# A change to a kernel

A Trainium2 kernel in Tile. Each change is traced through the code before it is run; then its result is given, and at the end why.

## The inputs

From the reference program:

~~~python
D_MODEL = 1024
BATCH = 1
SEQ = 1024
DEPTH = 2
N_Q_A = 8
N_KV_A = 2
HEAD_DIM_A = 64
W_A = N_Q_A * HEAD_DIM_A
W_KV_A = N_KV_A * HEAD_DIM_A
WINDOW = 128
BLOCK = 128
N_HEADS_B = 4
HEAD_DIM_B = 128
W_B = N_HEADS_B * HEAD_DIM_B
N_HEADS_C = 4
DK_C = 128
DV_C = 256
WK_C = N_HEADS_C * DK_C
WV_C = N_HEADS_C * DV_C
GATE_RANK = 16
GATE_TEMP = 16.0
N_MEM = 256
N_HEADS_M = 4
HEAD_DIM_M = 128
W_M = N_HEADS_M * HEAD_DIM_M
CHUNK = 16
EPS = 1e-6
MASK_VALUE = -1e30
MIN_GATE = 1e-30
N_EVEN = (DEPTH + 1) // 2
N_ODD = DEPTH // 2
EVEN_SIZES = (W_A, W_KV_A, W_KV_A, W_A, W_B, W_B, W_B, W_B, W_B, W_M, W_M)
ODD_SIZES = (WK_C, WK_C, WV_C, WV_C, GATE_RANK, GATE_RANK, W_M, W_M)
EVEN_IN = sum(EVEN_SIZES)
ODD_IN = sum(ODD_SIZES)
MIX_EVEN = W_A + W_B + W_M
MIX_ODD = WV_C + W_M
kernel_name = "hybrid_bidir_swa_hgrn2_gla_mem"
_drawn_inputs = setup_inputs
def setup_inputs(seed: int = 0) -> dict:
    key = jax.random.key(seed)
    ks = jax.random.split(key, 18)
    nrm = lambda k, shape, scale: jax.random.normal(k, shape, jnp.float32) * scale
    return {
        "x": nrm(ks[0], (BATCH, SEQ, D_MODEL), 1.0),
        "mem": nrm(ks[1], (BATCH, N_MEM, D_MODEL), 1.0),
        "norm_even": 1.0 + nrm(ks[2], (N_EVEN, D_MODEL), 0.02),
        "w_in_even": nrm(ks[3], (N_EVEN, D_MODEL, EVEN_IN), D_MODEL ** -0.5),
        "sink": nrm(ks[4], (N_EVEN, N_Q_A), 0.5),
        "lb_param": nrm(ks[5], (N_EVEN, 2, W_B), 0.5),
        "hgrn_norm": 1.0 + nrm(ks[6], (N_EVEN, W_B), 0.02),
        "w_out_even": nrm(ks[7], (N_EVEN, MIX_EVEN, D_MODEL), MIX_EVEN ** -0.5),
        "norm_odd": 1.0 + nrm(ks[8], (N_ODD, D_MODEL), 0.02),
        "w_in_odd": nrm(ks[9], (N_ODD, D_MODEL, ODD_IN), D_MODEL ** -0.5),
        "w_gate_up": nrm(ks[10], (N_ODD, 2, GATE_RANK, WK_C), GATE_RANK ** -0.5),
        "b_gate": nrm(ks[11], (N_ODD, 2, WK_C), 0.1),
        "gla_norm": 1.0 + nrm(ks[12], (N_ODD, WV_C), 0.02),
        "w_out_odd": nrm(ks[13], (N_ODD, MIX_ODD, D_MODEL), MIX_ODD ** -0.5),
        "mem_norm": 1.0 + nrm(ks[14], (D_MODEL,), 0.02),
        "w_mem_kv": nrm(ks[15], (DEPTH, D_MODEL, 2 * W_M), D_MODEL ** -0.5),
        "final_norm": 1.0 + nrm(ks[16], (D_MODEL,), 0.02),
    }
def setup_inputs(seed=0):
    import zlib
    import numpy as np
    out = dict(_drawn_inputs(seed))
    spreads = {}
    factors = {'norm_even': 4.539,
     'sink': 8.0,
     'hgrn_norm': 6.768,
     'norm_odd': 3.461,
     'b_gate': 3.184,
     'gla_norm': 6.894,
     'mem_norm': 8.0,
     'final_norm': 2.858}
    for name, (base, spread) in spreads.items():
        noise = np.random.default_rng([zlib.crc32(name.encode()), seed]).standard_normal(out[name].shape)
        drawn = base * np.exp(spread * noise) if base else spread * noise
        out[name] = __import__('jax').numpy.asarray(drawn.astype(out[name].dtype))
    for name, factor in factors.items():
        out[name] = (out[name] * factor).astype(out[name].dtype)
    return out
~~~

## The kernel

This version passes the check below. Parts that the changes do not touch are left out, as marked.

~~~python
import math
from contextlib import ExitStack
import concourse.bass as bass
import concourse.tile as tile
from concourse import mybir
from concourse.masks import make_identity
from concourse._compat import with_exitstack
F32 = mybir.dt.float32
F32R = mybir.dt.float32r
I32 = mybir.dt.int32
AF = mybir.ActivationFunctionType
ALU = mybir.AluOpType
AX = mybir.AxisListType
PSUM = bass.MemoryType.PSUM
P = 128
D = 1024
SEQ = 1024
NT = SEQ // P
KT = D // P
EPS = 1e-6
NMEM = 256
MASK = -1e30
def sub(a, off, dims):
    return bass.AP(tensor=a.tensor, offset=a.offset + off, ap=[a.ap[0]] + [list(d) for d in dims])
def f32(a):
    return a.bitcast(F32)
@with_exitstack
def tile_kernel(ctx, tc, x, mem, norm_even, w_in_even, sink, lb_param, hgrn_norm, w_out_even,
# ... lines 29 to 32 left out
    w_in = [w_in_even[0], w_in_odd[0]]
    w_out = [w_out_even[0], w_out_odd[0]]
    cp = ctx.enter_context(tc.tile_pool(name="cp", bufs=1))
    sb = ctx.enter_context(tc.tile_pool(name="sb", bufs=1))
    pp = ctx.enter_context(tc.tile_pool(name="pp", bufs=1, space=PSUM))
    dp = ctx.enter_context(tc.tile_pool(name="dp", bufs=1, space=bass.MemoryType.DRAM))
    BUFS = dict(hT=4, wr=2, wh=3, wl=3, big=2, t8=3, i4=4, s4=4, ms=3, xi=2, t2=3, sf=4, sm=7, sm5=2, tsm=2)
    PTAG = dict(mm="mm", lv="lv", at="at", so="so", u="lv", kt="at")
    PBUFS = dict(mm=2, lv=2, at=2, so=2)
    n_ = [0]
    def st(shape, tag, dt=F32):
        n_[0] += 1
        return sb.tile(shape, dt, tag=tag, name=f"{tag}_{n_[0]}", bufs=BUFS[tag])
    def pt(tag, shape=(P, 512)):
        n_[0] += 1
        tag = PTAG[tag]
        return pp.tile(list(shape), F32, tag=tag, name=f"p{tag}_{n_[0]}", bufs=PBUFS[tag])
    ident = cp.tile([P, P], F32, name="ident", tag="ident")
    make_identity(nc, ident)
    NV = 52
    vrow = st([NV, P], "t2")
    V_NE, V_NO, V_MN, V_HN, V_GN, V_LB, V_BG = 0, 8, 16, 24, 28, 36, 44
    for off, src, n in ((V_NE, norm_even[0], 8), (V_NO, norm_odd[0], 8), (V_MN, mem_norm, 8),
                        (V_HN, hgrn_norm[0], 4), (V_GN, gla_norm[0], 8)):
# ... lines 57 to 61 left out
    vec = cp.tile([P, NV], F32, name="vec", tag="vec")
    nc.vector.tensor_copy(vec, vps)
    lbv = vec[:, V_LB:V_LB + 8]
    lbt = cp.tile([P, 4, 8], F32, name="lbt", tag="lbt")
# ... lines 66 to 69 left out
    nc.vector.reciprocal(lbx, lbe)
    nc.vector.tensor_tensor(lbe, lbe, lbx, ALU.mult)
    nc.vector.tensor_tensor(lblo, lbe, lbe, ALU.subtract)
    nc.vector.tensor_scalar(lb1, lblo, -1.0, 1.0, ALU.mult, ALU.add)
    mi = cp.tile([P, 2, 32], I32, name="mi", tag="mi")
    nc.gpsimd.iota(mi[:, 0, :], pattern=[[0, 32]], base=0, channel_multiplier=1)
    nc.gpsimd.iota(mi[:, 1, :], pattern=[[1, 32]], base=0, channel_multiplier=0)
    nc.vector.tensor_tensor(mi[:, 0, :], mi[:, 0, :], mi[:, 1, :], ALU.bitwise_xor)
    nc.vector.tensor_scalar(mi[:, 0, :], mi[:, 0, :], 31, None, ALU.bitwise_and)
    masks = {}
    for w in (16, 8, 4, 2, 1):
        m = cp.tile([P, 32], I32, name=f"mask{w}", tag=f"mask{w}")
        if w < 16:
            nc.vector.tensor_scalar(mi[:, 1, :], mi[:, 0, :], float(w), None, ALU.is_ge)
            nc.vector.tensor_scalar(m, mi[:, 0, :], float(2 * w), None, ALU.is_lt)
            nc.vector.tensor_tensor(m, m, mi[:, 1, :], ALU.mult)
        else:
            nc.vector.tensor_scalar(m, mi[:, 0, :], float(w), None, ALU.is_lt)
        masks[w] = m
    qsc = cp.tile([P, 4], F32, name="qsc", tag="qsc")
    nsl = cp.tile([P, 8], F32, name="nsl", tag="nsl")
    skr = cp.tile([P, 8], F32, name="skr", tag="skr")
    sks = cp.tile([P, 8], F32, name="sks", tag="sks")
    nc.gpsimd.dma_start(skr, sink[0:1, :].to_broadcast([P, 8]) if hasattr(sink, "to_broadcast") else sink[0].partition_broadcast(P))
    for h in range(8):
        g, kv = h % 4, h // 4
        nc.gpsimd.memset(qsc[64 * kv:64 * kv + 64, g:g + 1], 0.125 * 2.0 ** (h + 1))
        nc.gpsimd.memset(nsl[:, h:h + 1], -(2.0 ** -(h + 1)))
        nc.vector.tensor_scalar(sks[:, h:h + 1], skr[:, h:h + 1], 2.0 ** (h + 1), None, ALU.mult)
    def rsqrt(ss, n, scale):
        w = st([P, 3, 8], "sm")
        a, y, t = (w[:, i, :n] for i in range(3))
        nc.vector.tensor_scalar(a, ss, scale, EPS, ALU.mult, ALU.add)
        ti = t.bitcast(I32)
        nc.vector.tensor_scalar(ti, a.bitcast(I32), 1, None, ALU.logical_shift_right)
        nc.vector.tensor_scalar(y.bitcast(I32), ti, -1, 0x5F3759DF, ALU.mult, ALU.add)
        for _ in range(3):
            nc.vector.tensor_tensor(t, y, y, ALU.mult)
            nc.vector.scalar_tensor_tensor(t, t, -0.5, a, ALU.mult, ALU.mult)
            nc.vector.scalar_tensor_tensor(y, t, 1.5, y, ALU.add, ALU.mult)
        return y
    def load(dst, src):
        return tc.keep_in_program_order(nc.sync.dma_start(dst, src))
    def half(th):
        return slice(th * 512, th * 512 + 512)
    def split_w(raw, hi, lo):
        nc.scalar.copy(hi, raw)
        nc.vector.tensor_tensor(lo, raw, f32(hi), ALU.subtract)
    def load_fm(w, cols):
        n = sum(c[1] for c in cols)
        raw = st([P, KT, n], "wr")
        o = 0
        for c0, m in cols:
            load(raw[:, :, o:o + m], w[:, c0:c0 + m].rearrange("(k p) c -> p k c", p=P))
            o += m
        hi, lo = st([P, KT, n], "wh", F32R), st([P, KT, n], "wl", F32R)
        split_w(raw, hi, lo)
        return hi, lo, n
    def load_tm(w, c0, n=256):
        r = []
        for kh in range(2):
            raw = st([P, KT // 2, n], "wr")
            load(raw, w[kh * 512:kh * 512 + 512, c0:c0 + n].rearrange("(k p) c -> p k c", p=P))
            hi, lo = st([P, KT // 2, n], "wh", F32R), st([P, KT // 2, n], "wl", F32R)
            split_w(raw, hi, lo)
            r.append((hi, lo))
        return r
    def mm3(ps, items):
        last = len(items) - 1
        for i, (ah, al, bh, bl) in enumerate(items):
            nc.tensor.matmul(ps, ah, bh, start=(i == 0), stop=False)
            nc.tensor.matmul(ps, ah, bl, start=False, stop=False)
            nc.tensor.matmul(ps, al, bh, start=False, stop=(i == last))
    class Unit:
        def __init__(self, load, run):
            self.load, self.run = load, run
    def then(run):
        return Unit(None, run)
    def proj_fm(w, cols, hT, cb):
        box = []
        def run():
            hi, lo, n = box[0]
            for th in range(len(hT)):
                hh, hl = hT[th]
                ps = pt("mm")[:n, :hh.shape[-1]]
                mm3(ps, [(hi[:, k, :], lo[:, k, :], hh[:, k, :], hl[:, k, :]) for k in range(KT)])
                with tc.high_priority():
                    cb(th, ps)
        return Unit(lambda: box.append(load_fm(w, cols)), run)
    def proj_tm(w, c0, hT, cb, n=256, nt=NT):
        box = []
        def run(t0):
            r = box[0]
            for t in range(t0, min(t0 + 4, nt)):
                ps = pt("mm")[:, :n]
                hh, hl = hT[t // 4]
                ts = slice((t % 4) * P, (t % 4) * P + P)
                mm3(ps, [(hh[:, k, ts], hl[:, k, ts], r[k // 4][0][:, k % 4, :], r[k // 4][1][:, k % 4, :])
                         for k in range(KT)])
                with tc.high_priority():
                    cb(t, ps)
        yield Unit(lambda: box.append(load_tm(w, c0, n)), lambda: run(0))
        if nt > 4:
            yield then(lambda: run(4))
    def norm_T(tiles, gv, hh, hl):
        n = len(tiles)
        ss = st([P, 8], "sm")
        xn = []
        for i, xt in enumerate(tiles):
            if i % 2 == 0:
                x2 = st([P, 2, D], "t8")
            xn.append(x2[:, i % 2, :])
            nc.scalar.activation(xn[i], xt, AF.Square, accum_out=ss[:, i:i + 1])
        y = rsqrt(ss[:, :n], n, 1.0 / D)
        for i, xt in enumerate(tiles):
            nc.vector.tensor_scalar(xn[i], xt, y[:, i:i + 1], None, ALU.mult)
        for k in range(KT):
            ps = pt("so")
            for i in range(n):
                nc.tensor.transpose(ps[:, i * P:(i + 1) * P], xn[i][:, k * P:(k + 1) * P], ident)
            pv = ps[:, :n * P]
            g = vec[:, gv + k:gv + k + 1]
            nc.scalar.activation(hh[:, k, :], pv, AF.Identity, scale=g)
            nc.vector.scalar_tensor_tensor(hl[:, k, :], pv, g, f32(hh[:, k, :]), ALU.mult, ALU.subtract)
    def new_hT(l):
        return [tuple(st([P, KT, 512], "hT", F32R) for i in range(2)) for th in range(2)]
    N = SEQ
    def scan(X, f, q, cq, kf, kb, ksum, V, dv, done):
        KF, QB, QF, KB = range(4)
# ... lines 199 to 207 left out
        lv = pt("lv", (P, 256))
        ks = ksum()
# ... lines 210 to 220 left out
        AT = None
# ... lines 222 to 268 left out
        AT = st([P, NT, P], "s4")
# ... lines 270 to 276 left out
        def keysT(sl, g):
            ps = pt("kt")
            for i in range(4):
                c = 4 * g + i
                nc.tensor.transpose(ps[:, i * P:(i + 1) * P], X[:, sl, c * P:(c + 1) * P], ident)
            kT = st([P, 4, P], "t2")
            nc.scalar.copy(kT.rearrange("p c t -> p (c t)"), ps)
            return kT
        nsb = 1024 // dv
        SB = [st([P, nsb, dv], "s4") for _ in range(NT // nsb)]
        def Sb(c):
            return SB[c // nsb][:, c % nsb, :]
        kT = None
        for c in range(NT - 1, 0, -1):
            if c % 4 == 3:
                kT = keysT(KB, c // 4)
            u = pt("u")
            nc.tensor.matmul(u[:, :dv], kT[:, c % 4, :], V(c), start=True, stop=True)
            if c == NT - 1:
                nc.vector.tensor_copy(Sb(c - 1), u[:, :dv])
            else:
                nc.vector.scalar_tensor_tensor(Sb(c - 1), Sb(c), T2[:, 1, c:c + 1], u[:, :dv],
                                               ALU.mult, ALU.add)
        yield
        Sf = None
        no = 512 // dv
        kT = ps = None
        for c in range(NT):
            g, i = c // 4, c % 4
            if i == 0:
                kT = keysT(KF, g)
            if c % no == 0:
                ob = st([P, no, dv], "t2")
                ss = st([P, 8], "sm")
            cs = slice(c * P, (c + 1) * P)
            po = pt("so")
            ops = [(AT[:, c, :], V(c))]
            if c > 0:
                ops.append((X[:, QF, cs], Sf))
            if c < NT - 1:
                ops.append((X[:, QB, cs], Sb(c)))
            for j, (a, b) in enumerate(ops):
                nc.tensor.matmul(po[:, :dv], a, b, start=(j == 0), stop=(j == len(ops) - 1))
            if c < NT - 1:
                u = pt("u")
                nc.tensor.matmul(u[:, :dv], kT[:, i, :], V(c), start=True, stop=True)
                S2 = st([P, dv], "sf")
                if c == 0:
                    nc.vector.tensor_copy(S2, u[:, :dv])
                else:
                    nc.vector.scalar_tensor_tensor(S2, Sf, T2[:, 0, c:c + 1], u[:, :dv], ALU.mult, ALU.add)
                Sf = S2
            oi = c % no
            nc.scalar.activation(ob[:, oi, :], po[:, :dv], AF.Square, accum_out=ss[:, oi:oi + 1])
            nc.scalar.copy(ob[:, oi, :], po[:, :dv])
            if oi == no - 1:
                y = rsqrt(ss[:, :no], no, 1.0 / dv)
                for n in range(no):
                    nc.vector.tensor_scalar(ob[:, n, :], ob[:, n, :], y[:, n:n + 1], None, ALU.mult)
                for j in range(dv // P):
                    ps = pt("kt", (P, no * P))
                    for n in range(no):
                        nc.tensor.transpose(ps[:, n * P:(n + 1) * P], ob[:, n, j * P:(j + 1) * P], ident)
                    done(j, slice((c + 1 - no) * P, (c + 1) * P), ps)
            if c % 2 == 1:
                yield
    def mem_norm_T():
        tiles = []
        for i in range(2):
            mt = st([P, D], "i4")
            load(mt, mem[i * P:(i + 1) * P, :])
            tiles.append(mt)
        mT = st([P, 2, KT, NMEM], "big", F32R)
        norm_T(tiles, V_MN, mT[:, 0], mT[:, 1])
        return mT[:, 0], mT[:, 1]
    def mem_kv(l, mT):
        kvt = st([P, 2, N], "t8")
        for h in range(4):
            yield proj_fm(w_mem_kv[l], [(h * P, P)], [mT],
                          lambda th, ps, h=h: nc.scalar.copy(kvt[:, 0, h * NMEM:(h + 1) * NMEM], ps))
        for j in range(2):
            yield from proj_tm(w_mem_kv[l], 512 + 256 * j, [mT], lambda t, ps, j=j: nc.scalar.copy(
                kvt[:, 1, t * 512 + 256 * j:t * 512 + 256 * j + 256], ps), nt=2)
        yield then(lambda: nc.gpsimd.dma_start(kv_dram[l], kvt))
    def mem_attn(h, qT, kT, vv, dst):
        for th in range(2):
            PT = [st([P, 512], "t2") for _ in range(2)]
            pst = [pt("at") for _ in range(2)]
            for hf in range(2):
                s2 = pt("lv", (P, 2, NMEM))
                for i in range(2):
                    t = 4 * th + 2 * hf + i
                    nc.tensor.matmul(s2[:, i, :], qT[:, t * P:(t + 1) * P], kT[:, h, :], start=True, stop=True)
                nm = st([P, 3, 2], "sm")
                nc.vector.tensor_reduce(nm[:, 0, :], s2, AX.X, ALU.max, negate=True)
                pr = st([P, 2, NMEM], "t2")
                for i in range(2):
                    nc.scalar.activation(pr[:, i, :], s2[:, i, :], AF.Exp, bias=nm[:, 0, i:i + 1],
                                         accum_out=nm[:, 1, i:i + 1])
                nc.vector.reciprocal(nm[:, 2, :], nm[:, 1, :])
                for i in range(2):
                    nc.vector.tensor_scalar(pr[:, i, :], pr[:, i, :], nm[:, 2, i:i + 1], None, ALU.mult)
                for i in range(2):
                    for b in range(2):
                        c0 = (2 * hf + i) * P
                        nc.tensor.transpose(pst[b][:, c0:c0 + P], pr[:, i, b * P:(b + 1) * P], ident)
            nc.scalar.copy(PT[0], pst[0])
            nc.vector.tensor_copy(PT[1], pst[1])
            po = pt("so")
            for b in range(2):
                nc.tensor.matmul(po, vv[:, b, h * P:(h + 1) * P], PT[b], start=(b == 0), stop=(b == 1))
            nc.vector.tensor_copy(dst[:, half(th)], po)
            yield
    def win_bias():
        db = st([P, 384], "t2")
        di = st([P, 384], "t2", I32)
        dm = st([P, 384], "t2")
        nc.gpsimd.iota(di, pattern=[[-1, 384]], base=128, channel_multiplier=1)
        nc.vector.tensor_copy(db, di)
        nc.vector.tensor_scalar(dm, db, -1.0, None, ALU.mult)
        nc.vector.tensor_tensor(db, db, dm, ALU.min)
        nc.vector.tensor_scalar(dm, db, -128.0, MASK, ALU.is_lt, ALU.mult)
        nc.vector.tensor_tensor(db, db, dm, ALU.add)
        return db
    def win_attn(qA, kT, va, dst):
        db = win_bias()
        for qt in range(NT):
            b0, b1 = max(qt - 1, 0), min(qt + 1, NT - 1)
            nk = (b1 - b0 + 1) * P
            d0 = (b0 - qt + 1) * P
            qs = slice(qt * P, (qt + 1) * P)
            sm = st([P, 5, 8], "sm5")
            mx, sums, bia, es, ri = (sm[:, i, :] for i in range(5))
            prs = []
            for kv in range(2):
                ks = slice(64 * kv, 64 * kv + 64)
                pr = [st([P, 2, 384], "s4") for _ in range(2)]
                pr = [pr[g // 2][:, g % 2, :] for g in range(4)]
                prs.append(pr)
                for g in range(4):
                    h = 4 * kv + g
                    s = pt("lv")
                    nc.tensor.matmul(s[:, :nk], qA[g][ks, qs], kT[ks, b0 * P:b0 * P + nk], start=True, stop=True)
                    nc.vector.tensor_tensor_reduce(out=pr[g][:, :nk], in0=s[:, :nk], in1=db[:, d0:d0 + nk], scale=1.0,
                                                   scalar=sks[:, h:h + 1], op0=ALU.add, op1=ALU.max,
                                                   accum_out=mx[:, h:h + 1])
                hs = slice(4 * kv, 4 * kv + 4)
                nc.vector.tensor_tensor(bia[:, hs], mx[:, hs], nsl[:, hs], ALU.mult)
                nc.vector.tensor_tensor(es[:, hs], bia[:, hs], skr[:, hs], ALU.add)
                nc.scalar.activation(es[:, hs], es[:, hs], AF.Exp)
                for g in range(4):
                    h = 4 * kv + g
                    nc.scalar.activation(pr[g][:, :nk], pr[g][:, :nk], AF.Exp, bias=bia[:, h:h + 1],
                                         scale=2.0 ** -(h + 1), accum_out=sums[:, h:h + 1])
                nc.vector.tensor_tensor(ri[:, hs], sums[:, hs], es[:, hs], ALU.add)
                nc.vector.reciprocal(ri[:, hs], ri[:, hs])
                for g in range(4):
                    h = 4 * kv + g
                    nc.vector.tensor_scalar(pr[g][:, :nk], pr[g][:, :nk], ri[:, h:h + 1], None, ALU.mult)
            po = pt("so")
            nb = b1 - b0 + 1
            for kv in range(2):
                for b in range(nb):
                    ps = pt("at")
                    for g in range(4):
                        nc.tensor.transpose(ps[:, g * P:(g + 1) * P], prs[kv][g][:, b * P:(b + 1) * P], ident)
                    PT = st([P, 512], "t2")
                    (nc.scalar.copy if b != 1 else nc.vector.tensor_copy)(PT, ps)
                    nc.tensor.matmul(po[64 * kv:64 * kv + 64, :], va[:, b0 + b, 64 * kv:64 * kv + 64], PT,
                                     start=(b == 0), stop=(b == nb - 1))
            nc.vector.tensor_copy(dst[:, :, qs], po.rearrange("p (g t) -> p g t", g=4))
            yield
    def split_mix(mixes, t):
        ml = []
        for mx in mixes:
            for kh in range(2):
                src = mx[:, 2 * kh:2 * kh + 2, t * P:(t + 1) * P]
                ms = st([P, 2, 2, P], "ms", F32R)
                nc.scalar.copy(ms[:, 0], src)
                nc.vector.tensor_tensor(ms[:, 1], src, f32(ms[:, 0]), ALU.subtract)
                ml.append(ms)
        return ml
    def group_out(load_rows, mix, yout):
        ws = []
        def load_w(nh):
            r = []
            for kh in range(2):
                raw = st([P, 2, 512], "wr")
                load_rows(raw, kh, nh)
                hi, lo = st([P, 2, 512], "wh", F32R), st([P, 2, 512], "wl", F32R)
                split_w(raw, hi, lo)
                r.append((hi, lo))
            ws.append(r)
        def run(nh, t0):
            r = ws[nh]
            for t in range(t0, t0 + 2):
                ml = split_mix([mix], t)
                ps = pt("mm")
                mm3(ps, [(ml[k // 2][:, 0, k % 2, :], ml[k // 2][:, 1, k % 2, :], r[k // 2][0][:, k % 2, :],
                          r[k // 2][1][:, k % 2, :]) for k in range(4)])
                yt = st([P, 512], "xi")
                with tc.high_priority():
                    nc.scalar.copy(yt, ps)
                nc.gpsimd.dma_start(yout(t)[:, nh * 512:nh * 512 + 512], yt)
        loads = {(0, 0): 0, (0, 4): 1}
        for nh in range(2):
            for t0 in range(0, NT, 2):
                w = loads.get((nh, t0))
                yield Unit(None if w is None else lambda w=w: load_w(w), lambda nh=nh, t0=t0: run(nh, t0))
    def last_out(load_rows, mixes, xin, yin, finish):
        tiles = []
# ... lines 488 to 508 left out
    def x_dram(name):
        xs = [dp.tile([P, D], F32, name=f"{name}_{t}", tag=f"{name}_{t}") for t in range(NT)]
        return lambda t: xs[t]
    side = []
# ... lines 513 to 526 left out
    def until(n):
        while done_[0] < n and side_step():
            pass
    def chain(*gs):
        for g in gs:
            yield from g
    def weave(main, k):
        ready = []
        def flush():
            while ready:
                u = ready.pop(0)
                u.run()
                for _ in range(k):
                    side_step()
        for u in main:
            if isinstance(u, int):
                flush()
                until(u)
                continue
            if u.load is not None:
                u.load()
            flush()
            ready.append(u)
        flush()
    def rows_plain(l, r0):
        def fn(raw, kh, nh):
            a = r0 + kh * 256
            load(raw, w_out[l][a:a + 256, nh * 512:nh * 512 + 512].rearrange("(k p) c -> p k c", p=P))
        return fn
    def rows_win(raw, kh, nh):
        for kv in range(2):
            a = 256 * kv + 128 * kh
            load(raw[64 * kv:64 * kv + 64, :, :],
                 w_out[0][a:a + 128, nh * 512:nh * 512 + 512].rearrange("(k p) c -> p k c", p=64))
    def x_tile(t):
        return x[t * P:(t + 1) * P, :]
    def x_norm(hT):
        for th in range(2):
            tiles = []
            for i in range(4):
                xt = st([P, D], "i4")
                load(xt, x_tile(4 * th + i))
                tiles.append(xt)
            norm_T(tiles, V_NE, *hT[th])
            yield
    def gate(l, cols, hT, mix, j):
        def cb(th, ps):
            tmp = st([P, 512], "t2")
            nc.scalar.activation(tmp, ps, AF.Silu)
            ds = mix[0][:, j, half(th)]
            nc.vector.tensor_tensor(ds, ds, tmp, ALU.mult)
        return proj_fm(w_in[l], cols, hT, cb)
    def m_queries(l, hT, c_q, mix):
        kvt = st([P, 2, N], "t8")
        load(kvt, kv_dram[l])
        kT = kvt[:, 0, :].rearrange("p (h s) -> p h s", h=4)
        vv = kvt[:, 1, :].rearrange("p (t c) -> p t c", t=2)
        def attn(h, q):
            if mix[0] is None:
                mix[0] = mix_tile()
            yield from mem_attn(h, q, kT, vv, mix[0][:, h, :])
        for hp in range(2):
            qT = st([P, 2, N], "t8")
            for j in range(2):
                h = 2 * hp + j
                yield proj_fm(w_in[l], [(c_q + h * P, P)], hT, lambda th, ps, q=qT, j=j: nc.scalar.mul(
                    q[:, j, half(th)], ps, 128.0 ** -0.5))
                yield then(lambda h=h, q=qT[:, j, :]: side.append(attn(h, q)))
    def mix_tile():
        return st([P, 4, N], "big")
    O_QA, O_KA, O_GA, O_QB, O_ZF, O_ZB, O_IB, O_GB, O_QM, O_GM = (
        0, 512, 768, 1280, 1792, 2304, 2816, 3328, 3840, 4352)
    W0 = w_in[0]
    hT = new_hT(0)
    kv_dram = [dp.tile([P, 2, N], F32, name=f"kv{l}", tag=f"kv{l}") for l in range(2)]
    mT = mem_norm_T()
    xg = x_norm(hT)
    def start():
        for l in range(2):
            yield then(lambda: next(xg))
            yield from mem_kv(l, mT)
    mixA, mixB, mixM = [None], [None], [None]
    XB = [None]
    def b_head(h, V):
        q, f = st([P, N], "i4"), st([P, 2, N], "t8")
        kr = [st([P, N], "i4") for _ in range(2)]
        yield proj_fm(W0, [(O_QB + h * P, P)], hT, lambda th, ps: nc.scalar.activation(q[:, half(th)], ps, AF.Silu))
        for d, o in ((0, O_ZF), (1, O_ZB)):
            def cb(th, ps, d=d):
                lo, l1 = lblo[:, 4 * d + h:4 * d + h + 1], lb1[:, 4 * d + h:4 * d + h + 1]
                fs = f[:, d, half(th)]
                nc.scalar.activation(fs, ps, AF.Sigmoid)
                nc.scalar.activation(kr[d][:, half(th)], ps, AF.Sigmoid, scale=-1.0)
                nc.vector.tensor_scalar(fs, fs, l1, lo, ALU.mult, ALU.add)
                nc.vector.tensor_scalar(fs, fs, 1e-30, None, ALU.max)
            yield proj_fm(W0, [(o + h * P, P)], hT, cb)
        def fill(d):
            l1 = lb1[:, 4 * d + h:4 * d + h + 1]
            return lambda dst: nc.vector.tensor_scalar(dst, kr[d], l1, None, ALU.mult)
        def ksum():
            k = st([P, N], "s4")
            nc.vector.tensor_tensor(k, XB[0][:, 0, :], XB[0][:, 3, :], ALU.add)
            return k
        def done(j_, cs, ps):
            if mixB[0] is None:
                mixB[0] = mix_tile()
            nc.scalar.activation(mixB[0][:, h, cs], ps, AF.Identity, scale=vec[:, V_HN + h:V_HN + h + 1])
        def go():
            if XB[0] is None:
                XB[0] = st([P, 4, N], "big")
            side.append(scan(XB[0], f, q, 1.0, fill(0), fill(1), ksum, V, P, done))
        yield then(go)
    def even_main():
        for pair in range(2):
            Vt = st([P, NT, 256], "t8")
            yield from proj_tm(W0, O_IB + 256 * pair, hT, lambda t, ps, Vt=Vt: nc.vector.tensor_copy(Vt[:, t, :], ps))
            for j in range(2):
                yield from b_head(2 * pair + j, lambda c, j=j, Vt=Vt: Vt[:, c, 128 * j:128 * j + 128])
        yield 2
        for h in range(2):
            yield gate(0, [(O_GB + h * P, P)], hT, mixB, h)
        kva = st([P, 2, N], "t8")
        kT, va = kva[:, 0, :], kva[:, 1, :].rearrange("p (t c) -> p t c", c=P)
        kps = [None]
        def kv_cb(t, ps):
            nc.scalar.copy(va[:, t, :], ps[:, P:2 * P])
            if t % 4 == 0:
                kps[0] = st([P, 4, P], "t2")
            nc.scalar.copy(kps[0][:, t % 4, :], ps[:, 0:P])
            if t % 4 == 3:
                pk = pt("so")
                for i in range(4):
                    nc.tensor.transpose(pk[:, i * P:(i + 1) * P], kps[0][:, i, :], ident)
                nc.vector.tensor_copy(kT[:, half(t // 4)], pk)
        yield from proj_tm(W0, O_KA, hT, kv_cb)
        qA = []
        for g in range(4):
            qA.append(st([P, N], "i4"))
            yield proj_fm(W0, [(O_QA + g * 64, 64), (O_QA + 256 + g * 64, 64)], hT,
                          lambda th, ps, g=g: nc.scalar.activation(qA[g][:, half(th)], ps, AF.Identity,
                                                                   scale=qsc[:, g:g + 1]))
        yield 4
        for h in range(2, 4):
            yield gate(0, [(O_GB + h * P, P)], hT, mixB, h)
        mixA[0] = mix_tile()
        side.append(win_attn(qA, kT, va, mixA[0]))
        x1 = x_dram("x1")
        yield from group_out(rows_plain(0, 512), mixB[0], x1)
        yield from m_queries(0, hT, O_QM, mixM)
        yield 5
        for g in range(4):
            yield gate(0, [(O_GA + g * 64, 64), (O_GA + 256 + g * 64, 64)], hT, mixA, g)
        for h in range(4):
            yield 6 + h
            yield gate(0, [(O_GM + h * P, P)], hT, mixM, h)
        def finish(t, nh, tiles):
            if nh == 1:
                nc.gpsimd.dma_start(x2(t), tiles[t])
            if nh == 1 and t % 4 == 3:
                th = t // 4
                hT1.append((st([P, KT, 512], "hT", F32R), st([P, KT, 512], "hT", F32R)))
                norm_T(tiles[4 * th:4 * th + 4], V_NO, *hT1[th])
        yield then(lambda: last_out([rows_win, rows_plain(0, 1024)], [mixA[0], mixM[0]], x_tile, x1, finish))
    hT1 = []
    x2 = x_dram("x2")
    weave(chain(start(), even_main()), 3)
    O_QC, O_KC, O_VC, O_GC, O_R, O_QM1, O_GM1 = 0, 512, 1024, 2048, 3072, 3104, 3616
    W1 = w_in[1]
    wgr, wg = st([32, 2, 512], "s4"), st([P, 2, 512], "i4", F32R)
    nc.gpsimd.memset(wgr, 0.0)
    for d in range(2):
        nc.gpsimd.dma_start(wgr[16 * d:16 * d + 16, d, :], w_gate_up[0, d])
# ... lines 699 to 704 left out
        raw, wr = st([P, KT, 32], "t2"), st([P, KT, 64], "t2", F32R)
        def ld():
            load(raw, W1[:, O_R:O_R + 32].rearrange("(k p) c -> p k c", p=P))
            nc.scalar.copy(wr[:, :, 0:32], raw)
            nc.vector.tensor_tensor(wr[:, :, 32:64], raw, f32(wr[:, :, 0:32]), ALU.subtract)
# ... lines 710 to 722 left out
    XC = [None]
    mixC = [[None], [None]]
    mixM1 = [None]
    def c_head(h):
# ... lines 727 to 749 left out
        yield from proj_tm(W1, O_VC + 256 * h, hT1, lambda t, ps: nc.vector.tensor_copy(Vt[:, t, :], ps))
        def done(j, cs, ps):
            mix = mixC[h // 2]
            if mix[0] is None:
                mix[0] = mix_tile()
            gn = vec[:, V_GN + 2 * h + j:V_GN + 2 * h + j + 1]
            nc.scalar.activation(mix[0][:, 2 * (h % 2) + j, cs], ps, AF.Identity, scale=gn)
        def go():
            if XC[0] is None:
                XC[0] = st([P, 4, N], "big")
            side.append(scan(XC[0], f, q, 0.5, lambda dst: nc.scalar.copy(dst, k), lambda dst: nc.scalar.copy(dst, k),
                             lambda: k, lambda c: Vt[:, c, :], 256, done))
        yield then(go)
    n0 = done_[0] + (cur[0] is not None) + len(side)
    def c_gates(h):
        for j in range(2):
            yield gate(1, [(O_GC + h * 256 + j * P, P)], hT1, mixC[h // 2], 2 * (h % 2) + j)
# ... lines 767 to 787 left out
        def finish(t, nh, tiles):
            xt, hs = tiles[t], half(nh)
            if nh == 0:
                junk = st([P, 512], "t2")
                nc.scalar.activation(junk, xt[:, hs], AF.Square, accum_out=sq[0][:, 0, t:t + 1])
                return
            xn = st([P, D], "t8")
            nc.scalar.activation(xn[:, hs], xt[:, hs], AF.Square, accum_out=sq[1][:, 0, t:t + 1])
            nc.vector.tensor_tensor(sq[1][:, 1, t:t + 1], sq[0][:, 0, t:t + 1], sq[1][:, 0, t:t + 1], ALU.add)
            y = rsqrt(sq[1][:, 1, t:t + 1], 1, 1.0 / D)
            for i in range(2):
                hs = half(i)
                nc.vector.scalar_tensor_tensor(xn[:, hs], xt[:, hs], y[:, 0:1], fn[:, hs], ALU.mult, ALU.mult)
                nc.sync.dma_start(out[t * P:(t + 1) * P, hs], xn[:, hs])
        yield then(lambda: last_out([rows_plain(1, 512), rows_plain(1, 1024)], [mixC[1][0], mixM1[0]], x2, x3, finish))
    weave(odd_main(), 3)
_INS = ['x', 'mem', 'norm_even', 'w_in_even', 'sink', 'lb_param', 'hgrn_norm', 'w_out_even', 'norm_odd', 'w_in_odd',
        'w_gate_up', 'b_gate', 'gla_norm', 'w_out_odd', 'mem_norm', 'w_mem_kv', 'final_norm']
_OUTS = [((1, 1024, 1024), 'float32')]
def kernel(**inputs):
# ... lines 808 to 814 left out
    for name in _INS:
        a = _np.ascontiguousarray(inputs[name])
        arrays[f"in_{name}_dram"] = a
        args.append(nc.dram_tensor(f"in_{name}_dram", a.shape, _mybir.dt.from_np(a.dtype), kind="ExternalInput").ap())
    for i, (shape, dtype) in enumerate(_OUTS):
        dt = _mybir.dt.from_np(_np.dtype(dtype))
        args.append(nc.dram_tensor(f"out_{i}_dram", shape, dt, kind="ExternalOutput").ap())
# ... lines 822 to 826 left out
~~~

## The check

Each version is built for the chip and then run in the instruction-level simulator with its race detector on. The run must end, and the outputs must be finite and agree with the reference within bounds. A version can fail by a data race, a semaphore race, a deadlock, NaN or inf, wrong values, a read of memory that it has not written, or a refusal by the build. The simulator fills memory that was never written with NaN and refuses most reads of bytes that still belong to an earlier tile. Tile gives a tile its slot at its first write; tiles of one tag take their slots in the order in which the code first writes them, while other ready work may be reordered; a deadlock over slots is found when the kernel is built.

## Change 1, to the kernel above

~~~diff
--- before.py
+++ after.py
@@ -86,14 +86,11 @@
         else:
             nc.vector.tensor_scalar(m, mi[:, 0, :], float(w), None, ALU.is_lt)
         masks[w] = m
-    qsc = cp.tile([P, 4], F32, name="qsc", tag="qsc")
     nsl = cp.tile([P, 8], F32, name="nsl", tag="nsl")
     skr = cp.tile([P, 8], F32, name="skr", tag="skr")
     sks = cp.tile([P, 8], F32, name="sks", tag="sks")
     nc.gpsimd.dma_start(skr, sink[0:1, :].to_broadcast([P, 8]) if hasattr(sink, "to_broadcast") else sink[0].partition_broadcast(P))
     for h in range(8):
-        g, kv = h % 4, h // 4
-        nc.gpsimd.memset(qsc[64 * kv:64 * kv + 64, g:g + 1], 0.125 * 2.0 ** (h + 1))
         nc.gpsimd.memset(nsl[:, h:h + 1], -(2.0 ** -(h + 1)))
         nc.vector.tensor_scalar(sks[:, h:h + 1], skr[:, h:h + 1], 2.0 ** (h + 1), None, ALU.mult)
     def rsqrt(ss, n, scale):
@@ -300,7 +297,8 @@
         yield
         Sf = None
         no = 512 // dv
-        kT = ps = None
+        kT = None
+        late = []
         for c in range(NT):
             g, i = c // 4, c % 4
             if i == 0:
@@ -329,17 +327,22 @@
             oi = c % no
             nc.scalar.activation(ob[:, oi, :], po[:, :dv], AF.Square, accum_out=ss[:, oi:oi + 1])
             nc.scalar.copy(ob[:, oi, :], po[:, :dv])
+            if late and c % no == 0:
+                late.pop()()
             if oi == no - 1:
                 y = rsqrt(ss[:, :no], no, 1.0 / dv)
                 for n in range(no):
                     nc.vector.tensor_scalar(ob[:, n, :], ob[:, n, :], y[:, n:n + 1], None, ALU.mult)
-                for j in range(dv // P):
-                    ps = pt("kt", (P, no * P))
-                    for n in range(no):
-                        nc.tensor.transpose(ps[:, n * P:(n + 1) * P], ob[:, n, j * P:(j + 1) * P], ident)
-                    done(j, slice((c + 1 - no) * P, (c + 1) * P), ps)
+                def out_T(ob=ob, c=c):
+                    for j in range(dv // P):
+                        ps = pt("kt", (P, no * P))
+                        for n in range(no):
+                            nc.tensor.transpose(ps[:, n * P:(n + 1) * P], ob[:, n, j * P:(j + 1) * P], ident)
+                        done(j, slice((c + 1 - no) * P, (c + 1) * P), ps)
+                late.append(out_T)
             if c % 2 == 1:
                 yield
+        late.pop()()
     def mem_norm_T():
         tiles = []
         for i in range(2):
@@ -350,23 +353,29 @@
         norm_T(tiles, V_MN, mT[:, 0], mT[:, 1])
         return mT[:, 0], mT[:, 1]
     def mem_kv(l, mT):
-        kvt = st([P, 2, N], "t8")
+        kh, kl = st([P, 2, N], "t8", F32R), st([P, 2, N], "t8", F32R)
+        def put(i, c, ps):
+            nc.scalar.copy(kh[:, i, c], ps)
+            nc.vector.tensor_tensor(kl[:, i, c], ps, f32(kh[:, i, c]), ALU.subtract)
         for h in range(4):
             yield proj_fm(w_mem_kv[l], [(h * P, P)], [mT],
-                          lambda th, ps, h=h: nc.scalar.copy(kvt[:, 0, h * NMEM:(h + 1) * NMEM], ps))
+                          lambda th, ps, h=h: put(0, slice(h * NMEM, (h + 1) * NMEM), ps))
         for j in range(2):
-            yield from proj_tm(w_mem_kv[l], 512 + 256 * j, [mT], lambda t, ps, j=j: nc.scalar.copy(
-                kvt[:, 1, t * 512 + 256 * j:t * 512 + 256 * j + 256], ps), nt=2)
-        yield then(lambda: nc.gpsimd.dma_start(kv_dram[l], kvt))
-    def mem_attn(h, qT, kT, vv, dst):
+            yield from proj_tm(w_mem_kv[l], 512 + 256 * j, [mT], lambda t, ps, j=j: put(
+                1, slice(t * 512 + 256 * j, t * 512 + 256 * j + 256), ps), nt=2)
+        def store():
+            nc.gpsimd.dma_start(kv_dram[l][0], f32(kh))
+            nc.gpsimd.dma_start(kv_dram[l][1], f32(kl))
+        yield then(store)
+    def mem_attn(h, q, kT, vv, dst):
         for th in range(2):
-            PT = [st([P, 512], "t2") for _ in range(2)]
             pst = [pt("at") for _ in range(2)]
             for hf in range(2):
                 s2 = pt("lv", (P, 2, NMEM))
                 for i in range(2):
                     t = 4 * th + 2 * hf + i
-                    nc.tensor.matmul(s2[:, i, :], qT[:, t * P:(t + 1) * P], kT[:, h, :], start=True, stop=True)
+                    ts = slice(t * P, (t + 1) * P)
+                    mm3(s2[:, i, :], [(q[0][:, ts], q[1][:, ts], kT[0][:, h, :], kT[1][:, h, :])])
                 nm = st([P, 3, 2], "sm")
                 nc.vector.tensor_reduce(nm[:, 0, :], s2, AX.X, ALU.max, negate=True)
                 pr = st([P, 2, NMEM], "t2")
@@ -380,12 +389,17 @@
                     for b in range(2):
                         c0 = (2 * hf + i) * P
                         nc.tensor.transpose(pst[b][:, c0:c0 + P], pr[:, i, b * P:(b + 1) * P], ident)
-            nc.scalar.copy(PT[0], pst[0])
-            nc.vector.tensor_copy(PT[1], pst[1])
             po = pt("so")
+            hs = slice(h * P, (h + 1) * P)
             for b in range(2):
-                nc.tensor.matmul(po, vv[:, b, h * P:(h + 1) * P], PT[b], start=(b == 0), stop=(b == 1))
-            nc.vector.tensor_copy(dst[:, half(th)], po)
+                ph, pl = st([P, 512], "s4", F32R), st([P, 512], "s4", F32R)
+                nc.scalar.copy(ph, pst[b])
+                nc.vector.tensor_tensor(pl, pst[b], f32(ph), ALU.subtract)
+                vh, vl = vv[0][:, b, hs], vv[1][:, b, hs]
+                nc.tensor.matmul(po, vh, ph, start=(b == 0), stop=False)
+                nc.tensor.matmul(po, vl, ph, start=False, stop=False)
+                nc.tensor.matmul(po, vh, pl, start=False, stop=(b == 1))
+            nc.scalar.copy(dst[:, half(th)], po)
             yield
     def win_bias():
         db = st([P, 384], "t2")
@@ -398,53 +412,50 @@
         nc.vector.tensor_scalar(dm, db, -128.0, MASK, ALU.is_lt, ALU.mult)
         nc.vector.tensor_tensor(db, db, dm, ALU.add)
         return db
-    def win_attn(qA, kT, va, dst):
+    def win_attn(kv, qs_, kh, kl, va, dst):
         db = win_bias()
+        ks = slice(64 * kv, 64 * kv + 64)
+        hs = slice(4 * kv, 4 * kv + 4)
         for qt in range(NT):
             b0, b1 = max(qt - 1, 0), min(qt + 1, NT - 1)
-            nk = (b1 - b0 + 1) * P
+            nb = b1 - b0 + 1
+            nk = nb * P
             d0 = (b0 - qt + 1) * P
             qs = slice(qt * P, (qt + 1) * P)
-            sm = st([P, 5, 8], "sm5")
+            kk = slice(b0 * P, b0 * P + nk)
+            sm = st([P, 5, 4], "sm5")
             mx, sums, bia, es, ri = (sm[:, i, :] for i in range(5))
-            prs = []
-            for kv in range(2):
-                ks = slice(64 * kv, 64 * kv + 64)
-                pr = [st([P, 2, 384], "s4") for _ in range(2)]
-                pr = [pr[g // 2][:, g % 2, :] for g in range(4)]
-                prs.append(pr)
+            pr = [st([P, 2, 384], "s4") for _ in range(2)]
+            pr = [pr[g // 2][:, g % 2, :] for g in range(4)]
+            for g in range(4):
+                h = 4 * kv + g
+                s = pt("lv")[:, :nk]
+                nc.tensor.matmul(s, qs_[g][:, qs], kh[:, kk], start=True, stop=False)
+                nc.tensor.matmul(s, qs_[g][ks, qs], kl[ks, kk], start=False, stop=True)
+                nc.vector.tensor_tensor_reduce(out=pr[g][:, :nk], in0=s, in1=db[:, d0:d0 + nk], scale=1.0,
+                                               scalar=sks[:, h:h + 1], op0=ALU.add, op1=ALU.max,
+                                               accum_out=mx[:, g:g + 1])
+            nc.vector.tensor_tensor(bia, mx, nsl[:, hs], ALU.mult)
+            nc.vector.tensor_tensor(es, bia, skr[:, hs], ALU.add)
+            nc.scalar.activation(es, es, AF.Exp)
+            for g in range(4):
+                nc.scalar.activation(pr[g][:, :nk], pr[g][:, :nk], AF.Exp, bias=bia[:, g:g + 1],
+                                     scale=2.0 ** -(4 * kv + g + 1), accum_out=sums[:, g:g + 1])
+            nc.vector.tensor_tensor(ri, sums, es, ALU.add)
+            nc.vector.reciprocal(ri, ri)
+            for g in range(4):
+                nc.vector.tensor_scalar(pr[g][:, :nk], pr[g][:, :nk], ri[:, g:g + 1], None, ALU.mult)
+            po = pt("so", (P, 256))
+            for b in range(nb):
+                ps = pt("at")
                 for g in range(4):
-                    h = 4 * kv + g
-                    s = pt("lv")
-                    nc.tensor.matmul(s[:, :nk], qA[g][ks, qs], kT[ks, b0 * P:b0 * P + nk], start=True, stop=True)
-                    nc.vector.tensor_tensor_reduce(out=pr[g][:, :nk], in0=s[:, :nk], in1=db[:, d0:d0 + nk], scale=1.0,
-                                                   scalar=sks[:, h:h + 1], op0=ALU.add, op1=ALU.max,
-                                                   accum_out=mx[:, h:h + 1])
-                hs = slice(4 * kv, 4 * kv + 4)
-                nc.vector.tensor_tensor(bia[:, hs], mx[:, hs], nsl[:, hs], ALU.mult)
-                nc.vector.tensor_tensor(es[:, hs], bia[:, hs], skr[:, hs], ALU.add)
-                nc.scalar.activation(es[:, hs], es[:, hs], AF.Exp)
-                for g in range(4):
-                    h = 4 * kv + g
-                    nc.scalar.activation(pr[g][:, :nk], pr[g][:, :nk], AF.Exp, bias=bia[:, h:h + 1],
-                                         scale=2.0 ** -(h + 1), accum_out=sums[:, h:h + 1])
-                nc.vector.tensor_tensor(ri[:, hs], sums[:, hs], es[:, hs], ALU.add)
-                nc.vector.reciprocal(ri[:, hs], ri[:, hs])
-                for g in range(4):
-                    h = 4 * kv + g
-                    nc.vector.tensor_scalar(pr[g][:, :nk], pr[g][:, :nk], ri[:, h:h + 1], None, ALU.mult)
-            po = pt("so")
-            nb = b1 - b0 + 1
-            for kv in range(2):
-                for b in range(nb):
-                    ps = pt("at")
-                    for g in range(4):
-                        nc.tensor.transpose(ps[:, g * P:(g + 1) * P], prs[kv][g][:, b * P:(b + 1) * P], ident)
-                    PT = st([P, 512], "t2")
-                    (nc.scalar.copy if b != 1 else nc.vector.tensor_copy)(PT, ps)
-                    nc.tensor.matmul(po[64 * kv:64 * kv + 64, :], va[:, b0 + b, 64 * kv:64 * kv + 64], PT,
+                    nc.tensor.transpose(ps[:, g * P:(g + 1) * P], pr[g][:, b * P:(b + 1) * P], ident)
+                PT = st([P, 512], "t2")
+                (nc.scalar.copy if b != 1 else nc.vector.tensor_copy)(PT, ps)
+                for i in range(2):
+                    nc.tensor.matmul(po[64 * i:64 * i + 64, :], va[:, b0 + b, ks], PT[:, 256 * i:256 * i + 256],
                                      start=(b == 0), stop=(b == nb - 1))
-            nc.vector.tensor_copy(dst[:, :, qs], po.rearrange("p (g t) -> p g t", g=4))
+            nc.scalar.copy(dst[:, :, qs], po.rearrange("p (g t) -> p g t", g=2))
             yield
     def split_mix(mixes, t):
         ml = []
@@ -452,8 +463,9 @@
             for kh in range(2):
                 src = mx[:, 2 * kh:2 * kh + 2, t * P:(t + 1) * P]
                 ms = st([P, 2, 2, P], "ms", F32R)
-                nc.scalar.copy(ms[:, 0], src)
-                nc.vector.tensor_tensor(ms[:, 1], src, f32(ms[:, 0]), ALU.subtract)
+                with tc.high_priority():
+                    nc.scalar.copy(ms[:, 0], src)
+                    nc.vector.tensor_tensor(ms[:, 1], src, f32(ms[:, 0]), ALU.subtract)
                 ml.append(ms)
         return ml
     def group_out(load_rows, mix, yout):
@@ -554,9 +566,9 @@
             load(raw, w_out[l][a:a + 256, nh * 512:nh * 512 + 512].rearrange("(k p) c -> p k c", p=P))
         return fn
     def rows_win(raw, kh, nh):
-        for kv in range(2):
-            a = 256 * kv + 128 * kh
-            load(raw[64 * kv:64 * kv + 64, :, :],
+        for i in range(2):
+            a = 256 * kh + 128 * i
+            load(raw[64 * i:64 * i + 64, :, :],
                  w_out[0][a:a + 128, nh * 512:nh * 512 + 512].rearrange("(k p) c -> p k c", p=64))
     def x_tile(t):
         return x[t * P:(t + 1) * P, :]
@@ -577,28 +589,30 @@
             nc.vector.tensor_tensor(ds, ds, tmp, ALU.mult)
         return proj_fm(w_in[l], cols, hT, cb)
     def m_queries(l, hT, c_q, mix):
-        kvt = st([P, 2, N], "t8")
-        load(kvt, kv_dram[l])
-        kT = kvt[:, 0, :].rearrange("p (h s) -> p h s", h=4)
-        vv = kvt[:, 1, :].rearrange("p (t c) -> p t c", t=2)
+        kv = [st([P, 2, N], "t8", F32R) for _ in range(2)]
+        for i in range(2):
+            load(f32(kv[i]), kv_dram[l][i])
+        kT = [t[:, 0, :].rearrange("p (h s) -> p h s", h=4) for t in kv]
+        vv = [t[:, 1, :].rearrange("p (t c) -> p t c", t=2) for t in kv]
         def attn(h, q):
             if mix[0] is None:
                 mix[0] = mix_tile()
             yield from mem_attn(h, q, kT, vv, mix[0][:, h, :])
-        for hp in range(2):
-            qT = st([P, 2, N], "t8")
-            for j in range(2):
-                h = 2 * hp + j
-                yield proj_fm(w_in[l], [(c_q + h * P, P)], hT, lambda th, ps, q=qT, j=j: nc.scalar.mul(
-                    q[:, j, half(th)], ps, 128.0 ** -0.5))
-                yield then(lambda h=h, q=qT[:, j, :]: side.append(attn(h, q)))
+        for h in range(4):
+            q = [st([P, N], "i4", F32R) for _ in range(2)]
+            def cb(th, ps, q=q):
+                hs = half(th)
+                nc.scalar.mul(q[0][:, hs], ps, 128.0 ** -0.5)
+                nc.vector.scalar_tensor_tensor(q[1][:, hs], ps, 128.0 ** -0.5, f32(q[0][:, hs]), ALU.mult, ALU.subtract)
+            yield proj_fm(w_in[l], [(c_q + h * P, P)], hT, cb)
+            yield then(lambda h=h, q=q: side.append(attn(h, q)))
     def mix_tile():
         return st([P, 4, N], "big")
     O_QA, O_KA, O_GA, O_QB, O_ZF, O_ZB, O_IB, O_GB, O_QM, O_GM = (
         0, 512, 768, 1280, 1792, 2304, 2816, 3328, 3840, 4352)
     W0 = w_in[0]
     hT = new_hT(0)
-    kv_dram = [dp.tile([P, 2, N], F32, name=f"kv{l}", tag=f"kv{l}") for l in range(2)]
+    kv_dram = [[dp.tile([P, 2, N], F32, name=f"kv{l}_{i}", tag=f"kv{l}_{i}") for i in range(2)] for l in range(2)]
     mT = mem_norm_T()
     xg = x_norm(hT)
     def start():
@@ -645,8 +659,8 @@
         yield 2
         for h in range(2):
             yield gate(0, [(O_GB + h * P, P)], hT, mixB, h)
-        kva = st([P, 2, N], "t8")
-        kT, va = kva[:, 0, :], kva[:, 1, :].rearrange("p (t c) -> p t c", c=P)
+        ka, kb = st([P, 2, N], "t8", F32R), st([P, N], "i4", F32R)
+        va = st([P, NT, P], "i4")
         kps = [None]
         def kv_cb(t, ps):
             nc.scalar.copy(va[:, t, :], ps[:, P:2 * P])
@@ -657,27 +671,60 @@
                 pk = pt("so")
                 for i in range(4):
                     nc.tensor.transpose(pk[:, i * P:(i + 1) * P], kps[0][:, i, :], ident)
-                nc.vector.tensor_copy(kT[:, half(t // 4)], pk)
+                ts = half(t // 4)
+                for kv in range(2):
+                    r, o = slice(64 * kv, 64 * kv + 64), slice(64 - 64 * kv, 128 - 64 * kv)
+                    nc.scalar.copy(ka[r, kv, ts], pk[r, :])
+                    nc.vector.tensor_copy(ka[o, kv, ts], pk[r, :])
+                    nc.vector.tensor_tensor(kb[r, ts], pk[r, :], f32(ka[r, kv, ts]), ALU.subtract)
         yield from proj_tm(W0, O_KA, hT, kv_cb)
-        qA = []
-        for g in range(4):
-            qA.append(st([P, N], "i4"))
-            yield proj_fm(W0, [(O_QA + g * 64, 64), (O_QA + 256 + g * 64, 64)], hT,
-                          lambda th, ps, g=g: nc.scalar.activation(qA[g][:, half(th)], ps, AF.Identity,
-                                                                   scale=qsc[:, g:g + 1]))
+        def q_group(kv):
+            qs_ = []
+            for p in range(2):
+                qp = [st([P, N], "i4", F32R) for _ in range(2)]
+                qs_ += qp
+                def cb(th, ps, p=p, qp=qp):
+                    ts = half(th)
+                    r, o = slice(64 * kv, 64 * kv + 64), slice(64 - 64 * kv, 128 - 64 * kv)
+                    for j in range(2):
+                        sc = 0.125 * 2.0 ** (4 * kv + 2 * p + j + 1)
+                        a = slice(64 * j, 64 * j + 64)
+                        nc.scalar.mul(qp[j][r, ts], ps[a, :], sc)
+                        if j == kv:
+                            h_ = f32(qp[j][r, ts])
+                        else:
+                            tmp = st([P, 512], "t2", F32R)
+                            nc.scalar.mul(tmp[a, :], ps[a, :], sc)
+                            h_ = f32(tmp[a, :])
+                        nc.vector.scalar_tensor_tensor(qp[j][o, ts], ps[a, :], sc, h_, ALU.mult, ALU.subtract)
+                yield proj_fm(W0, [(O_QA + 256 * kv + 128 * p, P)], hT, cb)
+            def go():
+                if mixA[0] is None:
+                    mixA[0] = mix_tile()
+                side.append(win_attn(kv, qs_, ka[:, kv, :], kb, va, mixA[0][:, 2 * kv:2 * kv + 2, :]))
+            yield then(go)
+        def gate_A(kv):
+            for i in range(2):
+                c = O_GA + 256 * kv + 64 * i
+                yield gate(0, [(c, 64), (c + 128, 64)], hT, mixA, 2 * kv + i)
+        x1 = x_dram("x1")
         yield 4
+        yield from q_group(0)
         for h in range(2, 4):
             yield gate(0, [(O_GB + h * P, P)], hT, mixB, h)
-        mixA[0] = mix_tile()
-        side.append(win_attn(qA, kT, va, mixA[0]))
-        x1 = x_dram("x1")
-        yield from group_out(rows_plain(0, 512), mixB[0], x1)
-        yield from m_queries(0, hT, O_QM, mixM)
+        outB = group_out(rows_plain(0, 512), mixB[0], x1)
+        yield from (next(outB) for _ in range(4))
         yield 5
-        for g in range(4):
-            yield gate(0, [(O_GA + g * 64, 64), (O_GA + 256 + g * 64, 64)], hT, mixA, g)
+        yield from q_group(1)
+        yield from outB
+        yield from gate_A(0)
+        yield 6
+        mq = m_queries(0, hT, O_QM, mixM)
+        yield from (next(mq) for _ in range(4))
+        yield from gate_A(1)
+        yield from mq
         for h in range(4):
-            yield 6 + h
+            yield 7 + h
             yield gate(0, [(O_GM + h * P, P)], hT, mixM, h)
         def finish(t, nh, tiles):
             if nh == 1:
~~~

### Trace

1. Hunks in order.
 - Setup: `qsc` and its memsets go.
 - `scan`: output transposes are deferred through `late`; tags `t2`, PSUM `at`.
 - `mem_kv`: `kh`, `kl` (F32R, `t8`) replace `kvt`; two DRAM tiles per layer.
 - `mem_attn`: split products through `mm3`; `ph`, `pl` in `s4`.
 - `win_attn`: one kv group per call, a 128-row matmul plus a 64-row one, `po` (P, 256).
 - `split_mix`: high priority.
 - `rows_win`: new row order.
 - `m_queries`: two `t8` tiles, query pairs in `i4`.
 - `kv_dram`: a list of pairs.
 - `even_main`: `ka` in `t8`, `kb` and `va` in `i4`, `q_group` with four `i4` tiles per group, reordered units.

2. `qsc`. Its only printed reader was the old `qA` projection, which goes too. The new scale is `sc = 0.125 * 2.0 ** (4 * kv + 2 * p + j + 1)`, which is 0.25 for head 0 and 32 for head 7. The old constants were the same, so this closes.

3. `late`, dv=128, no=4. At c=3 `out_T` is appended with `ob=ob, c=c` bound. At c=4 `keysT` writes a new `kT`, a new `ob` is written, then `late.pop()()` runs. Are three `t2` slots enough? Live are the new `kT`, the old `ob` and the new `ob`: three. The readers of the previous `kT` ended with c=3. At c=7 a second closure is appended, and the final `late.pop()()` runs it. With dv=256, no=2, closures are appended at c=1, 3, 5, 7 and popped at c=2, 4, 6 and the end. At most one is pending. A gate `tmp` between yields is written and read inside one callback, so it releases by itself. Closed for the printed part; parts of `scan` are left out.

4. `mem_kv`. `put` writes the rounded part and then the remainder from one PSUM operand and one SBUF operand. Keys fill columns 256h..256h+255 for h=0..3. Values fill t*512+256*j for t, j in 0..1. All of `kh` and `kl` is written before `store`. Each tile is 8 KiB per partition, two of three `t8` slots. `norm_T` for four tiles also takes two, but its reads end in its own unit, and `store` precedes the second `next(xg)` in unit order. No cycle appears there.

5. `mem_attn`. `s2[:, 0, :]` and `s2[:, 1, :]` share one 2 KiB bank, and each `mm3` starts and stops before the next. The second start clears bits, not data, as the PSUM page of the Trainium skill states for `first_mm`; the first group is already complete. `po` starts only at b=0 and stops after the third matmul of b=1. The `s4` use is `ph`, `pl` twice, four tiles of 2 KiB in four slots, with reads that need nothing later. The values add up to hi·hi + lo·hi + hi·lo.

6. `win_attn` arithmetic. For kv=1, head j=0: `r`=64..127, `o`=0..63, `a`=0..63. `qp[0][r]` receives the rounded query, `tmp[a]` a second copy, and `qp[0][o]` the remainder. Both inputs of `scalar_tensor_tensor` start at partition 0. For j=1 they are `ps[64:128]` and `qp[1][64:128]`, aligned too. `ka[r]` and `ka[o]` both hold rounded keys, so the 128-row matmul gives (hi+lo)·khi. `qs_[g][ks, qs]` with `kl[ks, kk]` adds hi·klo. The unwritten half of `tmp` is never read.

7. Output mapping. `PT[:, 256*i:...]` holds g=2i and 2i+1, and lands in partitions 64i, chunk 2kv+gg: head 4kv+2i+gg. `gate_A` reads columns for head 4kv+i and 4kv+i+2 into chunk 2kv+i, which agrees. `rows_win` puts rows 256kh+128i+64k at partition 64i, chunk k: head 4kh+2i+k, which agrees. The two `po` halves are different quadrants, so their starts do not clear each other.

8. `m_queries` loads `f32(kv[i])` by DMA and multiplies as F32R. The stored bytes came from F32R tiles. The Trainium skill does not say how a builder would judge that view, so no fault is drawn from it.

9. Tag `i4`: how many tiles must live together? The constants give `i4=4`, and the diff does not alter `BUFS`. `st` passes `bufs=BUFS[tag]`. Besides the query pairs of `m_queries`, new `i4` tiles are `kb` ([P, N] F32R, 4 KiB), `va` ([P, NT, P], 4 KiB), and in `q_group`, `qp = [st([P, N], "i4", F32R) for _ in range(2)]` for each p.

10. First writes by hand. In `proj_tm(W0, O_KA, hT, kv_cb)`, t=0 writes `va`, and t=3 writes `kb`. Two slots are taken. Then `q_group(0)` p=0: the callback at th=0 writes `qp[0]` and `qp[1]`. Four slots are taken once any earlier `b_head` tiles are free. Then p=1: `nc.scalar.mul(qp[0][r, ts], ps[a, :], sc)` needs a fifth slot, and j=1 a sixth.

11. Can one of the four be released first? `va` is read by `nc.tensor.matmul(po[64 * i:64 * i + 64, :], va[:, b0 + b, ks], ...)`, and `kb` as `kl` by `qs_[g][ks, qs], kl[ks, kk]`, in both groups' calls. The p=0 tiles are `qs_[0]` and `qs_[1]`, read for qt=0..7 by `win_attn(0, ...)`.
 That generator enters `side` only through `yield then(go)` after the p=1 projection. Even if its g=0 work could go ahead, qt=0 takes g=2 and g=3 from the p=1 tiles, and the transposes for `va` read all four `pr` views. So the last reads of all four holders come after writes that wait for their slots.

12. Could side order or `yield 5` help? `until(5)` comes after `q_group(0)` in `even_main` and only issues work; it cannot reduce six tiles with overlapping lives to four. Later, `q_group(1)` would need the same six. The cycle does not depend on the left-out body of `side_step`.

13. Weighing: the arithmetic, layout and PSUM groups hold. The one certain fault is `i4`: six tiles needed together in four slots. The p=1 write waits for a release that waits for `win_attn(0)`, which waits for that write. The forecast is a deadlock over slots, found when the kernel is built.

Verdict before the run: it deadlocks (chance of passing: 4 in 100).

### Result

The version deadlocked.

~~~text
DeadlockException: Deadlock detected!
Tile i4_541_4501 (needed by I-4596, InstActivation from kernel.py::692) is waiting for a slot of tag 'i4' of pool 'sb' (bufs=4); all of that tag's slots are held by i4_456_3842, i4_457_3843, i4_536_4493, i4_537_4494.
Tile pmm_604_4829 (needed by I-4830, InstMatmult from kernel.py::137) is waiting for a slot of tag 'mm' of pool 'pp' (bufs=2); all of that tag's slots are held by pmm_550_4571, pmm_552_4602.
Tile wh_654_5076 (needed by I-5078, InstTensorCopy from kernel.py::113) is waiting for a slot of tag 'wh' of pool 'sb' (bufs=3); all of that tag's slots are held by wh_555_4635, wh_602_4825, wh_651_5070.
Tile wr_697_5299 (needed by I-5300, InstDMACopy from kernel.py::109) is waiting for a slot of tag 'wr' of pool 'sb' (bufs=2); all of that tag's slots are held by wr_653_5074, wr_694_5293.
If the tiles on a line above must be live at the same time, raise bufs= for their tag or give some of them another tag.
  line 869, in kernel: with _tile.TileContext(nc) as tc:
~~~

## Trying a fix

Steps 9 to 13 found this: `i4_541` waits while `i4_456`, `i4_457`, `i4_536` and `i4_537` hold all four slots. Queries need storage outside `i4`. After `yield 4`, `ka` leaves two `t8` slots, enough for two packed pairs; larger `bufs` would cost SBUF.

~~~diff
--- before.py
+++ after.py
@@ -682,5 +682,6 @@
             qs_ = []
             for p in range(2):
-                qp = [st([P, N], "i4", F32R) for _ in range(2)]
+                qt = st([P, 2, N], "t8", F32R)
+                qp = [qt[:, j, :] for j in range(2)]
                 qs_ += qp
                 def cb(th, ps, p=p, qp=qp):
~~~

`i4` then holds `kb` and `va`, while `t8` holds `ka` and two query tiles, exactly three. `yield 5` issues the first group's readers before the second group's writes, and `yield 6` comes before the `kv` loads. No space is added. Remaining risks are the F32R view filled by DMA, and `i4` or `t8` use in left-out odd-layer lines, now reached. Passing looks somewhat more likely than not. Chance of passing: 62 in 100.

The patched version passed the check.

The pass confirms that packed pairs in `t8` build and stay within the bounds; it was not run on a chip. The patch cures the fault without dropping a part of the change. It gives up the two spare `t8` slots: both fill beside `ka`. "Queries need storage outside `i4`" is too strong: four query tiles fit there if `kb` and `va` move. The forecast's odd-layer risks were guesses at left-out lines.

## Why change 1 failed

The tiles of a tag that must be live together may not exceed its `bufs`; the rule comes from the message and the code. Before the change, keys and values shared one `t8` tile, `kva`, and only the four `qA` tiles of this block used `i4`, so they fitted exactly. A query group of the change still needs four `i4` tiles at once; placing `kb` and `va` beside them brought the count to six.

On a chip. The build stops while the instructions are being ordered, so no program exists and nothing reaches a chip.

The trace in hindsight. The forecast was right, and steps 9 to 11 decided it; their count holds. Step 3 rested partly on left-out lines of `scan` and said so. Step 12 set `side_step` aside soundly, because the cycle needs nothing from it. Step 8 left the DMA through `f32` into an F32R tile open. The failing build stopped before simulation, but the patched version keeps those `m_queries` lines and passed the check. No second fault showed.

To carry over. When a change splits operands into pairs or moves long-lived tiles into a shared tag, count the tiles of the tag that must be live together, those written before their first consumer is issued included, and compare that with the tag's `bufs`.
